# A change to a kernel

A Trainium2 kernel in raw Bass. Each change is traced through the code before it is run; then its result is given, and at the end why.

## The inputs

From the reference program:

~~~python
D_MODEL = 1024
BATCH = 1
SEQ = 256
DEPTH = 1
N_META = 16
D_MIX = D_MODEL
D_HYENA = D_MIX // 2
D_HGRN = D_MIX - D_HYENA
HYENA_ORDER = 2
SHORT_CONV = 3
FILTER_EMB = 33
FILTER_BANDS = (FILTER_EMB - 1) // 2
FILTER_HIDDEN = 64
DECAY_TARGET = 1e-2
FAST_DECAY_PCT = 0.3
SLOW_DECAY_PCT = 1.5
HGRN_HEAD_DIM = 128
HGRN_HEADS = D_HGRN // HGRN_HEAD_DIM
CHUNK = 64
N_GROUPS = 8
EXPERTS_PER_GROUP = 8
N_EXPERTS = N_GROUPS * EXPERTS_PER_GROUP
TOP_K = 2
D_EXPERT = D_MODEL // 2
MOE_BLOCK = 128
D_HYENA_PROJ = (HYENA_ORDER + 1) * D_HYENA
D_HGRN_PROJ = 5 * D_HGRN
D_IN_PROJ = D_HYENA_PROJ + D_HGRN_PROJ
EPS = 1e-6
DEPTH_2 = 2
N_MEM = 256
N_BRANCH = 5
BRANCH_WIDTH = D_MODEL // 2
N_HEADS = 4
HEAD_DIM = BRANCH_WIDTH // N_HEADS
SB_BLOCK = 128
GMLP_BLOCK = 128
GM_GROUPS = 4
CONV_WIDTH = 4
ROPE_BASE = 10000.0
_first_inputs = second_inputs
_narrow_inputs = second_inputs
_drawn_inputs = setup_inputs
def setup_inputs(seed=0):
    out = dict(first_inputs(seed))
    for name, value in second_inputs(seed + 1).items():
        if name != "x":
            out[name + "_2"] = value
    return out
def setup_inputs(seed=0):
    import zlib
    import numpy as np
    out = dict(_drawn_inputs(seed))
    spreads = {}
    factors = {'lb_bwd': 4.615,
     'b_fgate_2': 26.088,
     'hgrn_norm': 3.975,
     'filt_freq': 3.375,
     'hyena_norm': 2.772,
     'norm_ffn': 3.011}
    for name, (base, spread) in spreads.items():
        noise = np.random.default_rng([zlib.crc32(name.encode()), seed]).standard_normal(out[name].shape)
        drawn = base * np.exp(spread * noise) if base else spread * noise
        out[name] = jnp.asarray(drawn.astype(out[name].dtype))
    for name, factor in factors.items():
        out[name] = (out[name] * factor).astype(out[name].dtype)
    return out
~~~

## The kernel

This version passes the check below. Parts that the changes do not touch are left out, as marked.

~~~python
import math
from contextlib import ExitStack
import numpy as np
import concourse.bass as bass
from concourse import mybir
F32 = mybir.dt.float32
I32 = mybir.dt.int32
ALU = mybir.AluOpType
ACT = mybir.ActivationFunctionType
AX = mybir.AxisListType.X
P = 128
D = 1024
KD = D // P
SEQ = 256
# ... lines 15 to 17 left out
HY = 3 * HALF // P
# ... lines 19 to 29 left out
NE, NG, EPG = 64, 8, 8
CAP = 32
GRP = 4
# ... lines 33 to 35 left out
NH, HD = 4, 128
# ... lines 37 to 61 left out
HEAD_SUMS = ((4, 0), (4, 1), (2, 1), (6, 0))
# ... lines 63 to 71 left out
OUT_BANK = (2, 1, 0, 5, 0, 1, 0, 1)
# ... lines 73 to 92 left out
def shape_constants():
    c = Pack()
    i = np.arange(P)
    c.add("ident", np.eye(P))
    c.add("ones", np.ones((P, P)))
# ... lines 98 to 104 left out
    half = HD // 2
    inv = (np.float32(10000.0) ** (-(np.arange(half, dtype=np.float32) / np.float32(half)))).astype(np.float32)
# ... lines 107 to 130 left out
def filter_constants():
# ... lines 132 to 137 left out
    for j, f in enumerate((cos, sin)):
# ... lines 139 to 142 left out
    for j, f in enumerate((cos, sin)):
# ... lines 144 to 150 left out
    for i, part in enumerate((icos, isin, -icos, isin)):
# ... lines 152 to 195 left out
class Chain:
    def __init__(self, eng, sem):
        self.eng, self.sem, self.base, self.n = eng, sem, 0, 0
    def tick(self, ins):
        self.n += 1
        ins.then_inc(self.sem, 1)
    def link(self, ins):
        self.tick(ins)
        self.eng.wait_ge(self.sem, self.base + self.n)
# ... lines 205 to 209 left out
    def __init__(self, arena, at=0):
        self.arena, self.at = arena, at
# ... lines 212 to 222 left out
def norm_sum(pe, ones, squares, n, out, done):
    for k in range(n):
        last = pe.matmul(out, ones, squares[:, k, :], start=(k == 0), stop=(k == n - 1))
    last.then_inc(done, 1)
def norm_rstd(act, chain, out, total, width, eps, done):
    chain.link(act.activation(out, total, ACT.Ln, bias=eps, scale=1.0 / width))
    act.activation(out, out, ACT.Exp, scale=-0.5).then_inc(done, 1)
def build_program(nc, d, spot):
    with ExitStack() as ctx:
        named = {}
        def sem(name):
            if name not in named:
                named[name] = nc.alloc_semaphore(name)
            return named[name]
        ring = ctx.enter_context(nc.sbuf_tensor("ring", [P, RING, WSLOT], F32))
        arena = ctx.enter_context(nc.sbuf_tensor("arena", [P, SHARED_W], F32))
# ... lines 239 to 241 left out
        ps = ctx.enter_context(nc.psum_tensor("ps", [P, 8, 512], F32))
# ... lines 243 to 260 left out
        ident, ones, eps = C("ident"), C("ones"), C("eps")
# ... lines 262 to 275 left out
        def xr(v):
            return v.rearrange("p a b -> p (a b)")
# ... lines 278 to 287 left out
        class Plan:
            def __init__(self, l, unit_base, job_base):
# ... lines 290 to 292 left out
                for group in groups:
                    for i, n in enumerate(group):
# ... lines 295 to 298 left out
                self.unit_at = {n: unit_base + i for i, n in enumerate(names)}
# ... lines 300 to 390 left out
        gate_sum = xr(post_sq).rearrange("p (k n) -> p k n", n=HALF)
# ... lines 392 to 400 left out
        g21 = xr(rt_k)[:, 0:HALF]
# ... lines 402 to 487 left out
        def layers_pe(pe):
            for plan in plans:
# ... lines 490 to 494 left out
                def strip(name, s, lhs=an):
# ... lines 496 to 506 left out
                def on_tokens(name, m, lhs=an):
# ... lines 508 to 517 left out
                def project(name, lhs=an):
# ... lines 519 to 529 left out
                last = pe.matmul(ps[:, 3, 0:SEQ], ones, an[:, 0, :], start=True, stop=True)
                if l == 0:
                    last = pe.matmul(ps[:, 3, SEQ:2 * SEQ], ones, post_sq[:, 0, :], start=True, stop=True)
# ... lines 533 to 535 left out
                for m in range(2):
                    last = pe.matmul(ps[:, 2, m:m + 1], rstd[0:1, m * P:(m + 1) * P], ones[0:1, 0:1], start=True, stop=True)
# ... lines 538 to 544 left out
                def causal_sum(out, lhs, weights):
                    pe.matmul(out, lhs(0), weights[:, 0:SEQ], start=True, stop=False, skip_group_check=True)
                    return pe.matmul(out[:, P:SEQ], lhs(1), weights[:, SEQ:3 * P], start=False, stop=True, skip_group_check=True)
# ... lines 548 to 562 left out
                for hd in range(NH):
# ... lines 564 to 567 left out
                    bank = ps[:, 4 + hd % 2, :]
                    pe.matmul(bank[:, 0:3 * P], C("notbefore"), sb_sp, start=True, stop=False, skip_group_check=True)
                    pe.matmul(bank[:, P:SEQ], ones, sb_sp[:, SEQ:3 * P], start=False, stop=True, skip_group_check=True).then_inc(sem("sr_ps"), 1)
# ... lines 571 to 586 left out
                for hd in range(NH):
# ... lines 588 to 593 left out
                    for st in range(2):
                        for mt in range(2):
                            last = pe.transpose(ps[:, 4 + hd % 2, mt * SEQ + st * P:mt * SEQ + (st + 1) * P],
                                                xa_l[:, hd % 2, st, mt * P:(mt + 1) * P], ident)
# ... lines 598 to 608 left out
                for k in range(KD // 2):
                    for half in range(2):
                        for gate in range(2):
                            at = FG * (2 * half + gate)
                            last = pe.matmul(ps[at:at + FG, 2, 0:SEQ], w_if[:, 2 * k + half, FG * gate:FG * (gate + 1)], an[:, 2 * k + half, :],
# ... lines 614 to 618 left out
                for tt in range(2):
                    last = pe.matmul(ps[:, 3, 4 * tt:4 * tt + 4], ml_g[0:4, 0, tt * P:(tt + 1) * P], ident[0:4, 0:4], start=True, stop=True)
# ... lines 621 to 633 left out
                for hd in range(NH):
# ... lines 635 to 641 left out
                    causal_sum(ps[:, 4 + hd % 2, SEQ:2 * SEQ], lambda kt: ones, ml_w[:, hd % 2, :]).then_inc(sem("mo_ps"), 1)
                    strip("rt_k", hd)
                def head_var(tag, at):
                    w(f"{tag}_sq", NH, NH)
                    for i in range(2):
                        last = pe.matmul(ps[:, at + i, :], mean_of, xr(hn_sq[:, 2 * i:2 * i + 2, :]), start=True, stop=True)
# ... lines 648 to 673 left out
                def product(bank, lhs, rhs, first, done):
                    n = lhs.shape[1]
                    for k in range(n):
                        last = pe.matmul(ps[:, bank, :], lhs[:, k, :], rhs[:, k, :], start=(first and k == 0), stop=(k == n - 1), skip_group_check=True)
                    last.then_inc(sem(done), 1)
                def turn(tt, half, bank):
                    for c in range(4):
                        at = half * HALF + c * P
                        last = pe.transpose(ps[:, bank, c * P:(c + 1) * P], merged[:, tt, at:at + P], ident)
                    last.then_inc(sem("turn_ps"), 1)
                G, U, Q = 7 * NBR, 3 * NBR, 4 * NBR
                x11, x12, x21, x22 = quarters(an)
# ... lines 686 to 754 left out
                def out_rows(i, rows):
                    t = unit_slot(plan.out_unit + i // 4).rearrange("p (s k m) -> p s k m", s=4, k=KD)
                    bank, first, ends = OUT_BANK[i], rows[0] in (0, 4) and (i >= 4 or rows[0] == 4), rows[-1] == KD - 1 if i >= 4 else rows[-1] == 3
                    for k in rows:
                        last = pe.matmul(ps[:, bank, 0:SEQ], t[:, i % 4, k, :], turned[:, k, :], start=(first and k == rows[0]),
                                         stop=(ends and k == rows[-1]), skip_group_check=True)
# ... lines 761 to 780 left out
                pe.matmul(ps[:, 2, 0:SEQ], ones, post_sq[:, 0, :], start=True, stop=False)
                w("post_sq", KD, KD)
                pe.matmul(ps[:, 2, 0:SEQ], ones, post_sq[:, KD - 1, :], start=False, stop=True).then_inc(sem("ss_post"), 1)
        def layers_act(act):
# ... lines 785 to 787 left out
            for plan in plans:
# ... lines 789 to 791 left out
                def take(name, i, dst, scale=None):
# ... lines 793 to 797 left out
                    ins = act.copy(dst, src) if scale is None else act.mul(dst, src, scale)
                    ins.then_inc(sem(f"job_out{j % 2}"), 1)
# ... lines 800 to 803 left out
                if l == 0:
                    for k in range(KD):
                        act.activation(an[:, k, :], x_tok[:, k, :], ACT.Square, scale=P1("norm_final", k)).then_inc(sem("sq_pre"), 1)
                        act.activation(post_sq[:, k, :], x_tok[:, k, :], ACT.Square).then_inc(sem("sq_last"), 1)
                else:
                    for k in range(KD):
                        act.wait_ge(sem("x_out"), ((l - 1) * KD + k) // 2 + 1)
                        act.mul(x_gain[:, k, :], x_tok[:, k, :], P2(l, "norm_pre", k)).then_inc(sem("x_gain"), 1)
                        act.activation(an[:, k, :], x_tok[:, k, :], ACT.Square).then_inc(sem("sq_pre"), 1)
                for dst, name in ((w_if, "w_if"), (gm_ws, "gm_ws")):
                    act.dma_start(xr(dst), d[name][l]).then_inc(sem("in_layer"), 16)
                act.dma_start(xr(gm_rows), d["gm_rows"][l].partition_broadcast(P)).then_inc(sem("in_rows"), 16)
# ... lines 816 to 824 left out
                for m in range(2):
                    j = job("gm_v", m)
                    job_done(act, j)
                    ins = act.activation(gm_v[:, m, :], ps[:, bank_of("gm_v", j), :], ACT.Gelu_apprx_tanh, scale=pre_col[:, m:m + 1])
                    ins.then_inc(sem(f"job_out{j % 2}"), 1)
# ... lines 830 to 839 left out
                def sb_softplus(hd):
# ... lines 841 to 847 left out
                    act.activation(sb_sp, sb_sp, ACT.Ln, bias=ones[:, 0:1]).then_inc(sem("sb_ln"), 1)
# ... lines 849 to 867 left out
                for hd in range(NH):
                    take("ml_q", hd, wide[:, hd, 3:3 + SEQ])
                    w("xt_ps", NH, hd + 1)
                    act.copy(xr(xa_t[:, hd % 2]), ps[:, 4 + hd % 2, :]).then_inc(sem("xa_t"), 1)
# ... lines 872 to 878 left out
                link(act.activation(wide_flat, wide_flat, ACT.Ln, bias=ones[:, 0:1]))
# ... lines 880 to 883 left out
                act.activation(ml_g[0:4, 2, :], ml_g[0:4, 2, :], ACT.Ln, bias=ones[0:4, 0:1]).then_inc(sem("mg_l"), 1)
                take("ml_v", 1, ml_v[:, 1, :])
                for i in range(4):
# ... lines 887 to 889 left out
                    if i == 2:
                        w("ml_rows_out", 16, 16)
                        act.dma_start(xr(ml_all), ml_rows_out[l].rearrange("a b -> (a b)").partition_broadcast(P)).then_inc(sem("in_ml_all"), 16)
# ... lines 893 to 914 left out
                def head_rstd(tag, at):
                    w(f"{tag}_var", 1, 1)
                    link(act.activation(xr(hn_r), ps[:, at:at + 2, :].rearrange("p a b -> p (a b)"), ACT.Ln, bias=eps))
                    act.activation(xr(hn_r), xr(hn_r), ACT.Exp, scale=-0.5).then_inc(sem(f"{tag}_r"), 1)
                unit_evacuated(act, plan, "rt_q")
                unit_evacuated(act, plan, "rt_k")
                for half in range(2):
                    act.dma_start(xr(rt_turned)[64 * half:64 * half + 64, :], rt_qk[64 - 64 * half:128 - 64 * half, :]).then_inc(sem("in_turned"), 16)
# ... lines 923 to 928 left out
                act.activation(xr(gm_u), xr(gm_u), ACT.Gelu_apprx_tanh).then_inc(sem("gm_gelu"), 1)
# ... lines 930 to 936 left out
                def sigmoid(b, i, tile):
                    w("gate_m", Q, 4 * b + i + 1)
                    link(act.activation(tile, tile, ACT.Ln, bias=ones[:, 0:1]))
                    act.activation(tile, tile, ACT.Exp, scale=-1.0).then_inc(sem("gate_r"), 1)
                def turn(i, tt, half, bank):
                    w("turn_ps", 4, i + 1)
                    act.copy(turned[:, 4 * half:4 * half + 4, tt * P:(tt + 1) * P], ps[:, bank, :].rearrange("p (c t) -> p c t", t=P)).then_inc(sem("turned"), 1)
# ... lines 944 to 988 left out
        def layers_dve(dve):
            vc = Chain(dve, sem("dve_layer_chain"))
            link, tick = vc.link, vc.tick
            link(dve.tensor_scalar(mean_of, ones, 1.0 / P, None, ALU.mult))
            for plan in plans:
# ... lines 994 to 1016 left out
                for k in range(1, KD):
                    w("sq_pre", KD, k + 1)
                    ins = dve.tensor_tensor(an[:, 0, :], an[:, 0, :], an[:, k, :], ALU.add)
                    if k < KD - 1 or l == 0:
                        link(ins)
                    else:
                        ins.then_inc(sem("pre_sum"), 1)
                if l == 0:
                    dve.scalar_tensor_tensor(an[:, 0, :], post_sq[:, 0, :], EPS, an[:, 0, :], ALU.mult, ALU.add).then_inc(sem("pre_sum"), 1)
                w("pre_r", 1, 1)
                for k in range(KD):
                    dve.tensor_tensor(an[:, k, :], x_gain[:, k, :], rstd[:, 0:SEQ], ALU.mult).then_inc(sem("pre_n"), 1)
# ... lines 1029 to 1083 left out
                def convolve(name, hd):
# ... lines 1085 to 1088 left out
                    for t in range(1, 4):
                        ins = dve.scalar_tensor_tensor(dst, wide[:, i, t:t + SEQ], P2(l, tap, 4 * t + hd), dst, ALU.mult, ALU.add)
                        if i == 7 and t == 3:
                            ins.then_inc(sem("ml_conv"), 1)
                        else:
                            link(ins)
# ... lines 1095 to 1113 left out
                tick(dve.tensor_tensor(xr(ml_q), xr(ml_q), wide_flat[:, 0:4 * SEQ], ALU.mult))
                link(dve.scalar_tensor_tensor(xr(ml_k), xr(ml_k), SCALE, wide_flat[:, 4 * SEQ:8 * SEQ], ALU.mult, ALU.mult))
# ... lines 1116 to 1164 left out
                def head_scale(src, tag, y, done):
                    w(f"{tag}_r", 1, 1)
                    link(dve.tensor_tensor(xr(src), xr(src), xr(hn_r), ALU.mult))
                    dve.tensor_tensor(xr(y), xr(y), xr(src), ALU.mult).then_inc(sem(done), 1)
# ... lines 1169 to 1171 left out
                for i in range(4):
                    t, qk = (v.rearrange("p (h t) -> p h t", t=SEQ)[:, 2 * i:2 * i + 2, :] for v in (xr(rt_turned), rt_qk))
# ... lines 1174 to 1226 left out
                def add_product(b, i, tile, bank, product, copied, done):
                    w(product, G, 7 * b + (2, 4, 7)[i])
                    w(copied, U, 3 * b + (1, 3, 2)[i])
                    dve.tensor_tensor(tile, ps[:, bank, :], tile, ALU.add).then_inc(sem(done), 1)
# ... lines 1231 to 1233 left out
                def gather(b, i, out, g, u):
# ... lines 1235 to 1247 left out
                    ins = dve.tensor_tensor(tile, src, g, ALU.mult)
                    if i == 2:
                        ins.then_inc(sem("up_x"), 1)
                        w("up_x", NBR, b + 1)
                    else:
                        link(ins)
                    w("merged", Q, 4 * b - 3 + i)
                    dve.tensor_tensor(out, out, tile, ALU.add).then_inc(sem("merged"), 1)
                operand_sums(an, x_sum, "x_s", (4, 0))
# ... lines 1257 to 1271 left out
                for b in range(NBR):
# ... lines 1273 to 1286 left out
                    if b == 0:
# ... lines 1288 to 1290 left out
                        dve.tensor_tensor(xr(y_all[:, 2]), xr(y_all[:, 2]), xr(gm_u), ALU.mult).then_inc(sem("gm_y"), 1)
# ... lines 1292 to 1307 left out
                for i in range(1, KD - 1):
                    w("post_sq", KD, i + 1)
                    ins = dve.tensor_tensor(post_sq[:, 0, :], post_sq[:, 0, :], post_sq[:, i, :], ALU.add)
                    if i < KD - 2:
                        link(ins)
                    else:
                        ins.then_inc(sem("post_sum"), 1)
# ... lines 1315 to 1369 left out
        mem_sq = [spectra[:, i, 2:4, :].rearrange("p a b -> p (a b)").rearrange("p (a b) -> p a b", b=SEQ) for i in range(2)]
        out_sq = xr(conv[:, 4:HY, :])[:, 0:KD * SEQ].rearrange("p (a b) -> p a b", b=SEQ)
        x_tok = h[:, :, META:T]
        an = a[:, :, 0:SEQ]
# ... lines 1374 to 1387 left out
        def _(sp):
            sp.dma_start(xr(h[:, 0:4, :]), d["h"][:, 0:4 * T]).then_inc(sem("in_h0"), 16)
            sp.dma_start(param1, d["param1"]).then_inc(sem("in_param1"), 16)
            first = ring[:, SLOT1[0], :].rearrange("p (s n) -> p s n", s=4)
            for i in range(4):
                sp.dma_start(first[:, i, :], d["w_first"][UNIT_ORDER[0]][:, i * KD * P:(i + 1) * KD * P]).then_inc(sem(f"w1_raw{i}"), 16)
                if i == 0:
                    sp.dma_start(xr(h[:, 4:KD, :]), d["h"][:, 4 * T:KD * T]).then_inc(sem("in_h1"), 16)
# ... lines 1396 to 1398 left out
            for u, unit in enumerate(UNIT_ORDER):
                if u == 0:
                    sp.dma_start(fw3[0:64, :, :], d["filt_w3"].rearrange("k (a b) -> k a b", b=HALF)).then_inc(sem("in_w3"), 16)
                    sp.dma_start(xr(window), d["features"][:, TZ:TZ + 3 * HALF]).then_inc(sem("in_w3"), 16)
# ... lines 1403 to 1440 left out
            sp.wait_ge(sem("ss_ffn"), 1)
# ... lines 1442 to 1467 left out
        def _(pe):
# ... lines 1469 to 1520 left out
            for o in range(2):
                bank = [spectrum_bank(o, i) for i in range(5)]
                for i in range(4):
                    if o == 1 and i >= 1:
                        pe.wait_ge(sem("odd_part"), 1) if i == 2 else pe.wait_ge(sem("spectrum"), 2 if i == 1 else 4)
                    pe.matmul(ps[:, bank[i], :], basis[:, i, :], filt[:, i % 2, 2 * (i // 2) + o, :], start=True, stop=False)
                for i in range(4):
                    last = pe.matmul(ps[:, bank[i], :], tail_basis[32 * i:32 * i + 32, :], filt[32 * i:32 * i + 32, 2, 2 * (i // 2) + o, :],
# ... lines 1529 to 1532 left out
                for tt in range(3):
                    rows = P if tt < 2 else 32
                    for i, sine in enumerate((0, 1, 1, 0)):
                        last = pe.matmul(ps[32 * i:32 * i + 32, bank[4], :], rest_basis[0:rows, sine, tt, :],
                                         filt[0:rows, tt, 2 * sine + o, :], start=(tt == 0), stop=(tt == 2))
                last.then_inc(sem("spectrum_ps"), 1)
            def conv_stage(n):
                o, k = n // 8, n % 8
                if k == 0:
# ... lines 1542 to 1545 left out
                    for tt in range(2):
                        for c in range(4):
                            last = pe.transpose(ps[:, TURN_BANK[tt], c * P:(c + 1) * P], conv[:, c, tt:2 * P:2], ident)
                        last.then_inc(sem("zt_ps"), 1)
                    for c in range(4):
                        for i in range(4):
                            last = pe.matmul(ps[32 * i:32 * i + 32, TURN_BANK[2], c * P:(c + 1) * P], conv[:, c, TAIL_AT:T], ident, start=True, stop=True)
# ... lines 1553 to 1565 left out
                elif k == 3:
                    pe.wait_ge(sem("yf"), 3 * o + 1)
                    for tt in range(3):
                        rows = P if tt < 2 else 32
                        for i, sine in enumerate((0, 0, 1, 1)):
# ... lines 1571 to 1573 left out
                else:
# ... lines 1575 to 1578 left out
                    for i in range(2):
                        for part in range(2):
                            pe.matmul(ps[:, BACK_BANK[c], i * FOLD:(i + 1) * FOLD], uf[:, i, part, c * P:(c + 1) * P], back_basis[:, i, part, :],
                                      start=(i == 0 and part == 0), stop=False, skip_group_check=True)
                    last = pe.matmul(ps[:, BACK_BANK[c], 0:T], y_rest[:, c * P:(c + 1) * P], irest, start=False, stop=True, skip_group_check=True)
# ... lines 1584 to 1589 left out
            for c in range(NCH):
# ... lines 1591 to 1594 left out
                for hd in range(NH):
                    last = pe.transpose(ps[0:CHH, VT_BANK[c], hd * P:(hd + 1) * P], hg[:, 12 + hd, c * CHH:(c + 1) * CHH], ident)
                last.then_inc(sem("vt_ps"), 1)
            def head_sum(hd):
                bank, half = HEAD_SUMS[hd]
                pe.wait_ge(sem("sq_head"), hd + 1)
                pe.matmul(ps[:, bank, half * SEQ:(half + 1) * SEQ], ones, head_sq[:, hd, :], start=True, stop=True).then_inc(sem("ss_head"), 1)
            def between(it, i):
                kind, n = BETWEEN[2 * it + i]
                if kind == "conv":
                    conv_stage(n)
                elif kind == "strip":
                    strip(n)
            def mixed(k):
                return conv[:, k, META:T] if k < 4 else hg[:, k - 4, META:T]
            for it in range(2 * NH):
                hd, bwd = it // 2, it % 2
                b = it % 2
                out = 1
                pe.wait_ge(sem("scan_in"), it + 1)
                if it >= 1:
                    pe.wait_ge(sem("scores"), it)
                    pe.wait_ge(sem("keys_t"), it)
                if it == 0:
                    pe.wait_ge(sem("vt"), 1)
                for c in range(NCH):
                    last = pe.matmul(ps[0:CHH, 6, c * CHH:(c + 1) * CHH], f_kk[:, b, c * CHH:(c + 1) * CHH],
                                     f_q[:, b, c * CHH:(c + 1) * CHH], start=(c == 0), stop=(c == NCH - 1), skip_group_check=True)
                last.then_inc(sem("scores_ps"), 1)
                if it == 0:
                    pe.wait_ge(sem("vt"), 2)
                for i in range(NCH - 1):
                    c = i + bwd
                    last = pe.transpose(ps[0:CHH, 7, i * P:(i + 1) * P], f_kk[:, b, c * CHH:(c + 1) * CHH], ident)
                last.then_inc(sem("keys_ps"), 1)
                if it == 0:
                    pe.wait_ge(sem("vt"), NCH)
                between(it, 0)
                pe.wait_ge(sem("keys_t"), it + 1)
                if it >= 1:
                    pe.wait_ge(sem("state"), it)
                for i in range(NCH - 1):
                    c = i + bwd
                    last = pe.matmul(ps[:, 0, i * P:(i + 1) * P], kd_t[0:CHH, i, :], vt[c][0:CHH, hd * P:(hd + 1) * P],
                                     start=(i == 0), stop=(i == NCH - 2), skip_group_check=True)
                last.then_inc(sem("state_ps"), 1)
                between(it, 1)
                if it == 2 * NH - 1:
# ... lines 1643 to 1652 stand in the diff
                    pe.wait_ge(sem("head"), hd)
                for c in range(NCH):
                    last = pe.matmul(ps[:, out, c * CHH:(c + 1) * CHH], vt[c][0:CHH, hd * P:(hd + 1) * P],
                                     sc_m[0:CHH, b, c * CHH:(c + 1) * CHH], start=(c == 0 and not bwd), stop=False, skip_group_check=True)
                    if c != (NCH - 1 if bwd else 0):
                        i = c if bwd else c - 1
                        last = pe.matmul(ps[:, out, c * CHH:(c + 1) * CHH], states[:, b, i * P:(i + 1) * P],
                                         f_q[:, b, c * CHH:(c + 1) * CHH], start=False, stop=False, skip_group_check=True)
                last.then_inc(sem("scan_ps"), 1)
                if it == 5:
                    pe.wait_ge(sem("z"), 10)
                    head_sum(0)
                    head_sum(1)
            w_out = [weights(STRIPS + n) for n in range(KD)]
            pe.wait_ge(sem("mixed_hy"), 4)
            pe.wait_ge(sem("mixed_hg"), NH - 1)
            for n in range(4):
                for k in range(KD - 1):
                    pe.matmul(ps[:, 4 + n // 2, n % 2 * SEQ:(n % 2 + 1) * SEQ], w_out[n][:, k, :], mixed(k),
                              start=(k == 0 and n % 2 == 0), stop=False, skip_group_check=True)
                if n == 0:
                    head_sum(NH - 1)
            pe.wait_ge(sem("mixed_hg"), NH)
            pe.sem_inc(sem("unit_free"), 4)
            for n in range(4):
                pe.matmul(ps[:, 4 + n // 2, n % 2 * SEQ:(n % 2 + 1) * SEQ], w_out[n][:, KD - 1, :], mixed(KD - 1),
                          start=False, stop=(n % 2 == 1), skip_group_check=True).then_inc(sem("strip"), 1)
            def route(c):
                pe.wait_ge(sem("gained"), c + 1)
                for tt in range(2):
                    last = pe.matmul(ps[:, 2, tt * (NG + NE):(tt + 1) * (NG + NE)], an[:, c, tt * P:(tt + 1) * P], router[:, c, :],
# ... lines 1684 to 1699 stand in the diff
                for k in range(KD):
                    last = pe.matmul(ps[:, n % 2, 0:SEQ], w_out[n][:, k, :], mixed(k), start=(k == 0), stop=(k == KD - 1))
                last.then_inc(sem("strip"), 1)
                if n == 5:
                    pe.wait_ge(sem("in_router"), 16)
                    pe.wait_ge(sem("rstd_mem"), 1)
                    for c in range(4):
                        route(c)
                if n == 6:
                    route(4)
                if n == 7:
# ... lines 1711 to 1716 stand in the diff
            pe.matmul(ps[:, 7, NE:2 * NE], ones, chosen[:, 0, :], start=True, stop=False)
            pe.matmul(ps[:, 7, NE:2 * NE], C("before"), chosen[:, 1, :], start=False, stop=True)
            pe.matmul(ps[:, 7, 2 * NE:3 * NE], ones, chosen[:, 0, :], start=True, stop=False)
            pe.matmul(ps[:, 7, 2 * NE:3 * NE], ones, chosen[:, 1, :], start=False, stop=True).then_inc(sem("slots_ps"), 1)
            def scatter(it, q):
                pe.wait_ge(sem("y_slot"), 4 * it + q + 1)
                for k in (2 * q, 2 * q + 1):
                    last = pe.matmul(ps[:, 4 + q, (k % 2) * SEQ:(k % 2 + 1) * SEQ], y_slot[:, k * P:(k + 1) * P], back,
                                     start=True, stop=True)
                last.then_inc(sem("scatter_ps"), 1)
            def expert_weights(it, v, first):
                s = FIRST_SLOT.get(v) if first else (v + 2) % RING
                if not first:
                    pe.wait_ge(sem(f"w2_in{s // 2 * 2}"), it * 32 + (v // RING + 1) * 16)
                elif v == 3:
                    pe.wait_ge(sem("spot_in"), 16)
                    return spot_w
                elif v == 11:
                    pe.wait_ge(sem("early_in"), 16)
                    pe.sem_inc(sem("w2_in0"), 16)
                    return early[:, :]
                else:
                    pe.wait_ge(sem(f"w2_in{s}"), 32 if v >= 7 else 16)
                return ring[:, s, :]
            def expert_group(it, mem_job=None):
                if mem_job == 0:
                    pe.wait_ge(sem("xn"), 4)
                    pe.wait_ge(sem("first_hot"), 1)
                else:
                    pe.wait_ge(sem("onehot"), it + 1)
                    pe.wait_ge(sem("scattered"), 4 * it)
                for k in range(KD):
                    for tt in range(2):
                        last = pe.matmul(ps[:, 4 + k // 4, (k % 4) * P:(k % 4 + 1) * P], xn[:, tt, k * P:(k + 1) * P],
                                         onehot[:, tt, :], start=(tt == 0), stop=(tt == 1))
                last.then_inc(sem("gather_ps"), 1)
                if mem_job == 0:
                    pe.wait_ge(sem("onehot"), 1)
                for tt in range(2):
                    last = pe.transpose(ps[:, 7, tt * P:(tt + 1) * P], weighted[:, tt, :], ident)
                last.then_inc(sem("back_ps"), 1)
                for v in range(8):
                    if v in (0, 2):
                        pe.wait_ge(sem("xg"), 2 * it + 1 + v // 2)
                    w = expert_weights(it, v, mem_job == 0).rearrange("p (k e n) -> p k e n", k=2, n=FE)
                    for k in range(2):
                        for e in range(GRP):
                            last = pe.matmul(ps[CAP * e:CAP * (e + 1), v // 4, :], xg[:, (v % 4) * 2 + k, CAP * e:CAP * (e + 1)],
                                             w[:, k, e, :], start=(v % 4 == 0 and k == 0), stop=(v % 4 == 3 and k == 1))
                    last.then_inc(sem("unit_free"), 1)
                    if v == 3 and mem_job is not None:
# ... lines 1768 to 1770 left out
                        tokens = an if l else mem_t0
# ... lines 1772 to 1782 left out
                for c in range(FE // P):
                    last = pe.transpose(ps[:, 6, c * P:(c + 1) * P], mid[:, c * P:(c + 1) * P], ident)
# ... lines 1785 to 1804 left out
        def _(act):
# ... lines 1806 to 1835 left out
            for n in range(RAW, WOVEN + 1):
# ... lines 1837 to 1842 left out
                if n == LEAD:
# ... lines 1844 to 1850 left out
                    act.activation(xr(rope), xr(rope), ACT.Sin).then_inc(sem("rope"), 1)
# ... lines 1852 to 1873 left out
            def head_rstd(hd):
                act.wait_ge(sem("ss_head"), hd + 1)
                bank, half = HEAD_SUMS[hd]
                norm_rstd(act, ac, head_sq[:, hd, :], ps[:, bank, half * SEQ:(half + 1) * SEQ], P, eps, sem("rstd_head"))
# ... lines 1878 to 1896 left out
            for it in range(2 * NH):
# ... lines 1898 to 1902 left out
                act.copy(xr(kd_t[0:CHH]), ps[0:CHH, 7, 0:(NCH - 1) * P]).then_inc(sem("keys_t"), 1)
# ... lines 1904 to 1908 left out
                if it == 4:
                    act.wait_ge(sem("yf"), 6)
                    act.dma_start(xr(mem_first), d["mem"]).then_inc(sem("in_mem"), 16)
                    act.dma_start(xr(router), d["router"]).then_inc(sem("in_router"), 16)
                if it >= 6:
                    act.wait_ge(sem("in_mem"), 16)
                    act.activation(mem_sq[it - 6], mem_first[:, 4 * (it - 6):4 * (it - 5), :], ACT.Square).then_inc(sem("sq_mem"), 1)
# ... lines 1916 to 1930 left out
            act.wait_ge(sem("ss_mem"), 1)
            norm_rstd(act, ac, hn_mem, ps[:, 7, 0:SEQ], D, eps, sem("rstd_mem"))
            for c in range(KD):
# ... lines 1934 to 1937 left out
                act.activation(out_sq[:, c, :], x_tok[:, c, :], ACT.Square).then_inc(sem("sq_ffn"), 1)
            act.wait_ge(sem("ss_ffn"), 1)
            norm_rstd(act, ac, tok_col, ps[:, 7, 0:2], D, eps, sem("tok_col"))
            act.wait_ge(sem("tok_col"), 1)
            for n, bank in enumerate((3, 6, 4, 5)):
                tt, half = n % 2, n // 2
                act.wait_ge(sem("xn_ps"), n + 1)
                act.activation(xn[:, tt, half * 512:(half + 1) * 512], ps[:, bank, :], ACT.Copy, scale=tok_col[:, tt:tt + 1]).then_inc(sem("xn"), 1)
# ... lines 1946 to 1949 left out
            for k in range(KD):
                act.activation(an[:, k, :], mem_first[:, k, :], ACT.Copy, scale=P2(1, "mem_norm", k)).then_inc(sem("mem_t1"), 1)
            def expert_group(it, mem_job=None):
# ... lines 1953 to 1964 left out
                act.copy(xr(mid_t), ps[:, 6, :]).then_inc(sem("mid_t"), 1)
# ... lines 1966 to 1972 left out
        def _(dve):
            vc = Chain(dve, sem("dve_chain"))
# ... lines 1975 to 2009 left out
            for k in range(1, KD):
                dve.wait_ge(sem("squares"), k + 1)
                ins = dve.tensor_tensor(sum_sq, a[:, 0, :] if k == 1 else sum_sq, a[:, k, :], ALU.add)
                if k < KD - 1:
                    link(ins)
                else:
                    ins.then_inc(sem("sq_mix"), 1)
# ... lines 2017 to 2146 left out
                link(dve.tensor_tensor(r3, c3, c3[:, :, mid_at:mid_at + 1].to_broadcast([P, NCH, CHH]), ALU.subtract))
                from_chunk, to_chunk = (slice(1, NCH), slice(0, NCH - 1)) if bwd else (slice(0, NCH - 1), slice(1, NCH))
                dve.tensor_tensor(decay[:, b, :], r3[:, from_chunk, end_at], c3[:, to_chunk, mid_at], ALU.add).then_inc(sem("cum"), 1)
            def scan_inputs(it):
                hd, bwd, b = it // 2, it % 2, it % 2
                dve.wait_ge(sem("scan_exp"), 3 * it + 3)
                tick(dve.scalar_tensor_tensor(f_q[:, b, :], hg[:, hd, :], lb[:, bwd, 2, hd:hd + 1], f_q[:, b, :], ALU.mult, ALU.mult))
                dve.scalar_tensor_tensor(f_kk[:, b, :], hg[:, 4 + 4 * bwd + hd, :], -1.0, f_kk[:, b, :], ALU.add, ALU.mult).then_inc(sem("scan_in"), 1)
            for n in range(LEAD, WOVEN):
                if n < 20:
                    gate_strip(n)
                if n == 20:
                    decays(0)
                if n == 22:
                    scan_inputs(0)
                if n % 2:
                    conv_stage((n - LEAD) // 2)
                if n in (11, 13):
                    product(0, (n - 11) // 2)
            def save_head(it):
                hd = it // 2
                dve.wait_ge(sem("scan_ps"), it + 1)
                dve.tensor_copy(hg[:, 4 + hd, :], ps[:, 1, 0:T]).then_inc(sem("head"), 1)
            def head_scale(hd):
                dve.wait_ge(sem("rstd_head"), hd + 1)
                o = hg[:, 4 + hd, META:T]
                link(dve.scalar_tensor_tensor(o, o, P1("hgrn_norm", hd), head_sq[:, hd, :], ALU.mult, ALU.mult))
                dve.tensor_tensor(hg[:, hd, META:T], o, hg[:, 16 + hd, META:T], ALU.mult).then_inc(sem("mixed_hg"), 1)
            def between(it, i):
                kind, n = BETWEEN[2 * it + i]
                if kind == "conv":
                    conv_stage(n)
                elif kind == "strip" and strip_of(n) < HY:
                    short_conv(strip_of(n))
                elif kind == "strip":
                    late_evacuated(dve, n)
                    c = strip_of(n) - 28
                    e = sig[:, c % 2, :]
                    link(dve.tensor_scalar(e, e, 1.0, None, ALU.add))
                    link(dve.reciprocal(e, e))
                    dve.tensor_tensor(hg[:, 16 + c, :], hg[:, 16 + c, :], e, ALU.mult).then_inc(sem("gate"), 1)
            short_conv(LEAD)
            for it in range(2 * NH):
                b = it % 2
                dve.wait_ge(sem("scores_ps"), it + 1)
                mask = C("anticausal" if it % 2 else "causal", CHH).unsqueeze(1).to_broadcast([CHH, NCH, CHH])
                dve.tensor_tensor(sc_m[0:CHH, b, :].rearrange("p (c t) -> p c t", t=CHH), ps[0:CHH, 6, 0:T].rearrange("p (c t) -> p c t", t=CHH),
                                  mask, ALU.mult).then_inc(sem("scores"), 1)
                if it in (2, 4, 6):
# ... lines 2196 to 2202 stand in the diff
                u = ps[:, 0, :].rearrange("p (c n) -> p c n", n=P)
                dec = decay[:, b, :]
                chunks = range(NCH - 2, -1, -1) if it % 2 else range(NCH - 1)
                for n, i in enumerate(chunks):
                    if n == 0:
                        link(dve.tensor_scalar(st[:, i, :], u[:, i, :], dec[:, i:i + 1], None, ALU.mult))
                    else:
                        link(dve.tensor_tensor(st[:, i, :], st[:, chunks[n - 1], :], u[:, i, :], ALU.add))
                        ins = dve.tensor_scalar(st[:, i, :], st[:, i, :], dec[:, i:i + 1], None, ALU.mult)
                        if n < NCH - 2:
                            link(ins)
                        else:
# ... lines 2215 to 2221 stand in the diff
                    product(1, it - 1)
                if it == 6:
                    head_scale(0)
                    head_scale(1)
            dve.wait_ge(sem("gate"), NH)
            dve.wait_ge(sem("z"), 12)
            dve.wait_ge(sem("rstd_hy"), 1)
            for c in range(4):
                dve.scalar_tensor_tensor(conv[:, c, META:T], conv[:, c, META:T], P1("hyena_norm", c), rstd[:, 0:SEQ], ALU.mult, ALU.mult).then_inc(sem("mixed_hy"), 1)
# ... lines 2231 to 2237 stand in the diff
                job_evacuated(dve, WOVEN + c)
                dve.tensor_scalar(an[:, c, :], x_tok[:, c, :], P1("norm_ffn", c), None, ALU.mult).then_inc(sem("gained"), 1)
                if c == 3:
                    dve.wait_ge(sem("rstd_mem"), 1)
                    dve.wait_ge(sem("in_mem"), 16)
                    dve.wait_ge(sem("in_param2"), 16 * LAYERS)
                if 3 <= c < 7:
                    m = mem_first[:, 2 * c - 6:2 * c - 4, :]
                    dve.tensor_tensor(m, m, hn_mem.unsqueeze(1).to_broadcast([P, 2, SEQ]), ALU.mult).then_inc(sem("mem_hat"), 1)
            def sm(i, n=8):
                return small[:, 2 * i:2 * i + 2, 0:n]
            def bc(v, n):
                return v.to_broadcast([P, 2, n])
            def first_of(below, hot):
                link(dve.scalar_tensor_tensor(t1, below, 0.0, eight, ALU.is_ge, ALU.mult))
                link(dve.tensor_reduce(first, t1, AX, ALU.min))
                link(dve.tensor_tensor(hot, t1, bc(first, 8), ALU.is_equal))
            eight = C("eight").unsqueeze(1).to_broadcast([P, 2, 8])
            g_below, g_hot, e_sel, e1_hot, e2_hot, t1, e2_below = (sm(i) for i in (2, 3, 4, 5, 6, 8, 9))
            g_max, e1_max, second, first = (sm(i, 1) for i in (0, 1, 7, 10))
            total, w1, w2 = small[:, 22:24, 0:1], small[:, 22:24, 1:2], small[:, 22:24, 2:3]
            dve.wait_ge(sem("logits_ps"), 1)
            logits = ps[:, 2, 0:2 * (NG + NE)].rearrange("p (t n) -> p t n", t=2)
# ... lines 2261 to 2266 stand in the diff
            for tt in range(2):
                (link if tt else tick)(dve.tensor_reduce(e_sel[:, tt, :], pick[:, tt, :].rearrange("p (g e) -> p e g", g=NG), AX, ALU.add))
            link(dve.tensor_reduce(e1_max, e_sel, AX, ALU.max))
            link(dve.tensor_tensor(e_sel, e_sel, bc(e1_max, 8), ALU.subtract))
            first_of(e_sel, e1_hot)
            link(dve.scalar_tensor_tensor(e_sel, e1_hot, -BIG, e_sel, ALU.mult, ALU.add))
            link(dve.tensor_reduce(second, e_sel, AX, ALU.max))
            dve.tensor_tensor(e2_below, e_sel, bc(second, 8), ALU.subtract).then_inc(sem("route_arg"), 1)
            dve.wait_ge(sem("route_arg"), 1)
            first_of(e2_below, e2_hot)
            def spread(out, per_expert):
                for tt in range(2):
                    ins = dve.tensor_tensor(out[:, tt, :].rearrange("p (g e) -> p g e", g=NG), g_hot[:, tt, :].unsqueeze(2).to_broadcast([P, NG, EPG]),
                                            per_expert[:, tt, :].unsqueeze(1).to_broadcast([P, NG, EPG]), ALU.mult)
                    (link if tt else tick)(ins)
            link(dve.tensor_tensor(t1, e1_hot, e2_hot, ALU.add))
            spread(chosen, t1)
            dve.nop().then_inc(sem("chosen"), 1)
            dve.wait_ge(sem("slots_ps"), 1)
            link(dve.scalar_tensor_tensor(xr(slot_of), ps[:, 7, 0:2 * NE], 1.0, xr(chosen), ALU.add, ALU.mult))
            link(dve.tensor_scalar(xr(slot_of), xr(slot_of), -1.0, None, ALU.add))
            slots = C("slots").unsqueeze(1).to_broadcast([P, GRP, CAP])
            def hot(tt):
                return onehot[:, tt, :].rearrange("p (e s) -> p e s", e=GRP)
            def of_group(v, tt, g):
                return v[:, tt, bass.ds(g * GRP, GRP)].unsqueeze(2).to_broadcast([P, GRP, CAP])
            tick(dve.tensor_reduce(first[:, 0, :], ps[:, 7, 2 * NE:3 * NE], AX, ALU.max))
            for tt in range(2):
                (link if tt else tick)(dve.tensor_tensor(hot(tt), slots, of_group(slot_of, tt, 0), ALU.is_equal))
            dve.nop().then_inc(sem("first_hot"), 1)
            dve.wait_ge(sem("route_exp"), 4)
            link(dve.tensor_reduce(total, sm(2), AX, ALU.add))
            link(dve.tensor_scalar(w1, second, 1.0, None, ALU.add))
            link(dve.tensor_tensor(w1, w1, total, ALU.mult))
            link(dve.reciprocal(w1, w1))
            link(dve.tensor_tensor(w2, w1, second, ALU.mult))
            link(dve.tensor_tensor(e1_hot, e1_hot, bc(w1, 8), ALU.mult))
            link(dve.tensor_tensor(e2_hot, e2_hot, bc(w2, 8), ALU.mult))
            link(dve.tensor_tensor(e1_hot, e1_hot, e2_hot, ALU.add))
            spread(pick, e1_hot)
            for tt in range(2):
                ins = dve.tensor_tensor(weighted[:, tt, :].rearrange("p (e s) -> p e s", e=GRP), hot(tt), of_group(pick, tt, 0), ALU.mult)
            ins.then_inc(sem("onehot"), 1)
            link(dve.tensor_scalar(first[:, 0, :], first[:, 0, :], 1.0 / CAP, 0.5 - 0.5 / CAP, ALU.mult, ALU.add))
            link(dve.tensor_scalar(first[:, 0, :], first[:, 0, :], MAGIC, -MAGIC, ALU.add, ALU.add))
            dve.tensor_copy(rounds[:, 0:1], first[:, 0, :]).then_inc(sem("rounds"), 1)
            dve.wait_ge(sem("rounds"), 1)
            n_rounds = dve.value_load(rounds[0:1, 0:1], min_val=1, max_val=SEQ // CAP)
            mc = Chain(dve, sem("expert_chain"))
            per = 4
            with dve.Fori(0, n_rounds) as r:
                with dve.Fori(0, NGRP) as g:
# ... lines 2319 to 2322 left out
                    for j in range(2):
                        dve.tensor_copy(xr(xg[:, 4 * j:4 * j + 4, :]), ps[:, 4 + j, :]).then_inc(sem("xg"), 1)
# ... lines 2325 to 2328 left out
                    for tt in range(2):
                        ins = dve.tensor_tensor(weighted[:, tt, :].rearrange("p (e s) -> p e s", e=GRP), hot(tt), of_group(pick, tt, following), ALU.mult)
                    ins.then_inc(sem("onehot"), 1)
# ... lines 2332 to 2351 left out
                dve.tensor_scalar(xr(slot_of), xr(slot_of), -float(CAP), None, ALU.add).then_inc(sem("round_end"), 1)
# ... lines 2353 to 2378 left out
def expert_units(gate, up, down):
    out = np.empty((NGRP, 12, P, WSLOT), np.float32)
    for i, w in enumerate((gate, up)):
# ... lines 2382 to 2384 left out
def layout(a):
# ... lines 2386 to 2405 left out
    column.update({f"sb_{n}": i * w for i, n in enumerate("qkvz")})
    column.update({f"ml_{n}": ml + i * w for i, n in enumerate("qkvoz")})
    column.update({f"gm_{n}": gm + i * w for i, n in enumerate("uvz")})
    column.update({f"rt_{n}": rt + i * w for i, n in enumerate("qkvz")})
# ... lines 2410 to 2449 left out
~~~

## The check

Each version is built for the chip and then run in the instruction-level simulator with its race detector on. The run must end, and the outputs must be finite and agree with the reference within bounds. A version can fail by a data race, a semaphore race, a deadlock, NaN or inf, wrong values, a read of memory that it has not written, or a refusal by the build. The simulator fills memory that was never written with NaN and refuses most reads of bytes that still belong to an earlier tile. The race detector takes semaphore waits and drains, with what follows from them, as order. Queue order serves between TensorE's matmuls and transposes, except in the row-tile case below; on another engine it does not order a compute instruction's write after an earlier compute instruction's read, whatever the distance. It also counts as data races, when nothing orders them, two engines on one PSUM bank and 32-partition quadrant, reads included; two matmuls from different row tiles of one tiling mode into one bank and quadrant; and two Pool instructions in which different Q7 cores both read or both write the same 16 partitions, the cores being counted from each operand's start partition. A wait on an engine's compute instruction covers its earlier compute instructions. Most reads of SBUF or PSUM bytes last written under another tensor's name are refused, padding included.

## Change 1, to the kernel above

~~~diff
--- before.py
+++ after.py
@@ -1643,10 +1643,6 @@
                     pe.wait_ge(sem("sq_hy"), 1)
                     norm_sum(pe, ones, hyena_sq, 4, ps[:, 2, 0:SEQ], sem("ss_hy"))
                     head_sum(2)
-                    pe.wait_ge(sem("sq_mem"), 2)
-                    for k in range(KD):
-                        last = pe.matmul(ps[:, 7, 0:SEQ], ones, mem_sq[k // 4][:, k % 4, :], start=(k == 0), stop=(k == KD - 1))
-                    last.then_inc(sem("ss_mem"), 1)
                 pe.wait_ge(sem("scores"), it + 1)
                 pe.wait_ge(sem("state"), it + 1)
                 if hd >= 1 and not bwd:
@@ -1684,16 +1680,22 @@
                                      start=(c == 0 and tt == 0), stop=(c == KD - 1), skip_group_check=True)
                 if c == KD - 1:
                     last.then_inc(sem("logits_ps"), 1)
-                for tt in range(2):
-                    last = pe.transpose(ps[:, (3, 6, 4, 5)[c // 4 * 2 + tt], c % 4 * P:(c % 4 + 1) * P], an[:, c, tt * P:(tt + 1) * P], ident)
-                    if c % 4 == 3:
-                        last.then_inc(sem("xn_ps"), 1)
-                pe.wait_ge(sem("sq_ffn"), c + 1)
-                for tt in range(2):
-                    last = pe.matmul(ps[:, 7, tt:tt + 1], out_sq[:, c, tt * P:(tt + 1) * P], ones[:, 0:1],
-                                     start=(c == 0 and tt == 0), stop=(c == KD - 1), skip_group_check=True)
-                if c == KD - 1:
-                    last.then_inc(sem("ss_ffn"), 1)
+            def token_squares():
+                pe.wait_ge(sem("sum_ffn"), 1)
+                pe.wait_ge(sem("sq_ffn"), KD)
+                for c in (0, KD - 1):
+                    for tt in range(2):
+                        last = pe.matmul(ps[:, 7, tt:tt + 1], out_sq[:, c, tt * P:(tt + 1) * P], ones[:, 0:1],
+                                         start=(c == 0 and tt == 0), stop=(c == KD - 1), skip_group_check=True)
+                last.then_inc(sem("ss_ffn"), 1)
+            def tokens_turned():
+                for n, bank in enumerate((3, 6, 4, 5)):
+                    tt, half = n % 2, n // 2
+                    for c in range(4):
+                        last = pe.transpose(ps[:, bank, c * P:(c + 1) * P], an[:, 4 * half + c, tt * P:(tt + 1) * P], ident)
+                    last.then_inc(sem("xn_ps"), 1)
+            pe.wait_ge(sem("sum_mem"), 1)
+            pe.matmul(ps[:, 7, 0:SEQ], ones, mem_sq[0][:, 0, :], start=True, stop=True).then_inc(sem("ss_mem"), 1)
             for n in range(4, KD):
                 if n >= 6:
                     job_evacuated(pe, WOVEN + n - 2)
@@ -1711,6 +1713,8 @@
                     for c in range(5, KD):
                         route(c)
                     pe.sem_inc(sem("unit_free"), 2)
+            token_squares()
+            tokens_turned()
             pe.wait_ge(sem("chosen"), 1)
             pe.wait_ge(sem("tok_col"), 1)
             pe.matmul(ps[:, 7, 0:NE], C("before"), chosen[:, 0, :], start=True, stop=True)
@@ -2196,7 +2200,7 @@
                     save_head(it - 1)
                 if it < 2 * NH - 1:
                     decays(it + 1)
-                if it < 4 or it == 7:
+                if it < 4:
                     between(it, 0)
                 dve.wait_ge(sem("state_ps"), it + 1)
                 st = states[:, b, :].rearrange("p (c n) -> p c n", n=P)
@@ -2215,7 +2219,7 @@
                             ins.then_inc(sem("state"), 1)
                 if it < 2 * NH - 1:
                     scan_inputs(it + 1)
-                if 4 <= it < 7:
+                if 4 <= it:
                     between(it, 0)
                 between(it, 1)
                 if it in (1, 2):
@@ -2231,7 +2235,18 @@
             head_scale(2)
             save_head(2 * NH - 1)
             head_scale(NH - 1)
+            dve.wait_ge(sem("sq_mem"), 2)
+            link(dve.tensor_tensor(xr(mem_sq[0]), xr(mem_sq[0]), xr(mem_sq[1]), ALU.add))
+            link(dve.tensor_tensor(xr(mem_sq[0][:, 0:2, :]), xr(mem_sq[0][:, 0:2, :]), xr(mem_sq[0][:, 2:4, :]), ALU.add))
+            dve.tensor_tensor(mem_sq[0][:, 0, :], mem_sq[0][:, 0, :], mem_sq[0][:, 1, :], ALU.add).then_inc(sem("sum_mem"), 1)
             for c in range(KD):
+                if c >= 2:
+                    dve.wait_ge(sem("sq_ffn"), c)
+                    ins = dve.tensor_tensor(out_sq[:, 0, :], out_sq[:, 0, :], out_sq[:, c - 1, :], ALU.add)
+                    if c < KD - 1:
+                        link(ins)
+                    else:
+                        ins.then_inc(sem("sum_ffn"), 1)
                 dve.wait_ge(sem("strip"), STRIPS + ((c | 1) if c < 4 else c) + 1)
                 out = ps[:, 4 + c // 2, c % 2 * SEQ:(c % 2 + 1) * SEQ] if c < 4 else ps[:, c % 2, 0:SEQ]
                 dve.tensor_tensor(h[:, c, META:T], h[:, c, META:T], out, ALU.add).then_inc(sem(f"strip_out{c % 2}"), 1)
@@ -2261,6 +2276,7 @@
             lg, le = logits[:, :, 0:NG], logits[:, :, NG:NG + NE]
             link(dve.tensor_reduce(g_max, lg, AX, ALU.max))
             link(dve.tensor_tensor(g_below, lg, bc(g_max, 8), ALU.subtract))
+            dve.wait_ge(sem("ss_ffn"), 1)
             first_of(g_below, g_hot)
             link(dve.tensor_tensor(pick.rearrange("p t (g e) -> p t g e", g=NG), le.rearrange("p t (g e) -> p t g e", g=NG),
                                    g_hot.unsqueeze(3).to_broadcast([P, 2, NG, EPG]), ALU.mult))
~~~

### Trace

1. The hunks in order.
 - PE, it == 7: drops the `sq_mem` wait, eight matmuls into bank 7 and `ss_mem`.
 - PE `route`: loses its transposes (banks 3, 6, 4, 5; `xn_ps`) and its token squares (bank 7; `ss_ffn`). `token_squares` and `tokens_turned` are defined. One `ss_mem` matmul over `mem_sq[0][:, 0, :]` follows a `sum_mem` wait.
 - PE, after the n loop: calls both functions.
 - DVE scan, two hunks: `between(7, 0)` moves behind the state chain.
 - DVE after `head_scale(NH - 1)`: three adds over `mem_sq`, `sum_mem`; in the c loop six adds into `out_sq[:, 0, :]`, `sum_ffn`.
 - DVE routing: a new wait `ss_ffn` >= 1 before `first_of`.

2. Memory sum, values. `mem_sq[i]` views `spectra[:, i, 2:4, :]` as four rows of 256 per partition. The first add gives rows r0+r4, r1+r5, r2+r6, r3+r7. The second, on 512 columns, gives row 0 = r0+r2+r4+r6 and row 1 the odd ones. The third puts all eight in row 0. The ones matmul then sums over partitions, equal to the removed eight products. The first two adds are linked, so each later read is behind a wait. All operands are fp32 in SBUF with start partition 0, so neither the quadrant rule nor a PSUM input rule is touched.

3. Who writes these rows first? ACT does: `if it >= 6` squares into `mem_sq[it - 6]`, two increments, and DVE waits for `sq_mem` 2. Could a conv product still read `spectra`? ACT waited for `yf` 6 at it 4, and this write is unchanged.

4. Bank 7 around the new matmul. Its last scan user is the it 7 transpose, copied by ACT with `keys_t` 8; PE waited `keys_t` >= it + 1 = 8 before. Next, ACT reads `ps[:, 7, 0:SEQ]` after `ss_mem`, and `rstd_mem` comes from the Exp behind the linked Ln. PE waits `rstd_mem` at n == 5, well before `token_squares` writes bank 7. After that PE waits `tok_col` before `ps[:, 7, 0:NE]`. No bank conflict.

5. Can `sum_mem` close a cycle? PE needs it before strip n = 4. DVE reaches it after `head_scale(3)`, which needs `rstd_head` 4, thus `ss_head` 4, given by `head_sum(NH - 1)` at n == 0, earlier on PE. The ACT side, `head_rstd(3)`, sits in omitted lines. If it stood behind `act.wait_ge(sem("ss_mem"), 1)`, ACT would wait for PE, PE for DVE, DVE for ACT. The printed part shows the `ss_mem` wait followed directly by the norm and the per-c loop, and lines 1916 to 1930 ahead of it have room for the last head. Nothing printed puts the head behind the wait. This stays an unseen order, not a finding.

6. The DVE c loop. c = 0, 1: no addition. c = 2: wait `sq_ffn` 2 (squares 0 and 1), row 0 += row 1, linked. c = 4: wait 4, row 0 += row 3. c = 7: wait 7, row 0 += row 6, `sum_ffn` 1. Row 0 then holds 0 to 6; PE adds row 7 itself after `sq_ffn` 8. No row is missed or doubled.

7. Does waiting for `sq_ffn` c at step c deadlock? Square c - 1 needs x_tok row c - 1, written by DVE at step c - 1 and signalled by `strip_out`. ACT enters its loop after `rstd_mem`, behind `ss_mem`, behind `sum_mem`, which DVE gave before the loop. At c = 6 DVE needs `sq_ffn` 6 and strip n = 6; PE gives that strip after `route(0..3)`, needing `gained` 4, and the evacuation of strip 4, both already passed by DVE. At c = 7, square 6 needs only step 6. No cycle in the printed lines.

8. `token_squares` flags: c = 0, tt = 0 starts and clears the bank's bits; c = 0, tt = 1 finds column 1 clear and overwrites; the c = 7 pair accumulates. The Trainium skill (PSUM) gives exactly this: add where the bit is set, overwrite where clear. All four are full-height matmuls, so no row tiles mix. The values are the same sums.

9. `tokens_turned`: n = 0 is tt 0, half 0, bank 3; n = 1 tt 1, half 0, bank 6; n = 2 tt 0, half 1, bank 4; n = 3 tt 1, half 1, bank 5. ACT reads `enumerate((3, 6, 4, 5))` with the same tt and half, at `xn_ps` n + 1. Previously the order of increments was also 3, 6, 4, 5. ACT reads bank 3 while PE writes 6: different banks. Were banks 4 and 5 drained? DVE read them at c < 4 before `gained` 4, and PE has waited `gained` 8. Bank 6 held the last head sum, read by ACT before `rstd_head` 4, before `mixed_hg` 4, which PE waited for.

10. The transposes now come after `ss_ffn`, where it formerly covered them. Who may overwrite `an` on `ss_ffn` alone? ACT's `an` writes (`mem_t1`) follow its waits up to `xn_ps` 4, after which all sixteen transposes have completed, since PE matmuls complete in program order. ACT's `xn` writes are now only behind `ss_ffn` and `xn_ps` n + 1 while PE reads `an`. Yet `xn` is read in `expert_group` after ACT fills `an` with memory tokens, and `tokens = an if l` is used inside that same group, so the two are live together and should not share bytes. SP has a `ss_ffn` wait at line 1441 whose later DMAs are omitted; their destinations cannot be tested.

11. DVE routing after `logits_ps`. Formerly `logits_ps` 1 implied the squares of rows 0 to 6 had been read; now row 0 is read later. If `pick` or another scratch shares bytes with `out_sq`, the new `ss_ffn` wait precedes `first_of` and `pick`, closing it. The earlier writes are `g_max` and `g_below` in `small`. Against the transposes of `an`, the same scratch would have to share `an`'s bytes; the placement lines are omitted. DVE waiting there cannot hang: `ss_ffn` needs `gained` 8, `sum_ffn` 1 and `sq_ffn` 8, all given without any DVE action past the wait.

12. The moved `between(7, 0)`. PE runs its own `between(7, 0)` before `state_ps` 8, then `between(7, 1)` after. DVE now waits `state_ps` 8 first. PE's first half would have to need DVE's matching half for a cycle; at it 4 to 6 DVE's half is also behind `state_ps`, and there PE's half n feeds DVE's half n. PE's second half comes after `state_ps` 8 is issued, so DVE can reach its own first half. PE waits `state` 8 afterwards, and DVE gives it earlier now. `sq_hy` is waited for after `state_ps`. The content of `BETWEEN[14]` is omitted, but either kind fits this pattern.

13. Same-engine hazards: the `out_sq` adds are linked up to c = 6, and the c = 7 result is next touched by PE behind `sum_ffn`. The `mem_sq` third add is next read behind `sum_mem`. The removed waits leave no consumer unsignalled: `ss_mem`, `ss_ffn` and `xn_ps` still reach 1, 1 and 4.

14. Weighing: no printed line yields a fault. The riskiest new access is PE's late read of `an` in `tokens_turned`, closed for ACT by its `xn_ps` waits, and the in-place `out_sq` row 0, closed by `sum_ffn` and DVE's `ss_ffn` wait. A race through omitted placements or SP's DMAs is the main remaining chance; a hang through ACT's omitted order is second. The forecast is a pass.

Verdict before the run: it passes the check (chance of passing: 77 in 100).

### Result

The version passed the check. It also gave the right result on a Trainium2 chip.

## Why change 1 passed

A near version failed with a data race:

~~~text
RaceCondition: Single-core race (core 0)
WRITE(arena) without proper synchronization with prior op READ(arena) which is PE instruction #693, but this WRITE is only synchronized with PE instructions through #692.
Prior Instruction I-1157 :  PE Matmult wait:S[sq_ffn]>=8 out=[dt.float32@ps_set+3584:[[4096, 128], [1, 1]]] in=[dt.float32@arena_set+128:[[28300, 128], [1, 1]], dt.float32@arena_set+9738:[[28300, 128], [1, 128]]] start_tensor_calc=True stop_tensor_calc=False tile_size=(128, 128) tile_position=(0, 0) 
[cut]
~~~

From that version to this one:

~~~diff
--- before.py
+++ after.py
@@ -2277,4 +2277,5 @@
             link(dve.tensor_reduce(g_max, lg, AX, ALU.max))
             link(dve.tensor_tensor(g_below, lg, bc(g_max, 8), ALU.subtract))
+            dve.wait_ge(sem("ss_ffn"), 1)
             first_of(g_below, g_hot)
             link(dve.tensor_tensor(pick.rearrange("p t (g e) -> p t g e", g=NG), le.rearrange("p t (g e) -> p t g e", g=NG),
~~~

The change moves the token-square matmuls behind the last `route` matmul, which carries `logits_ps`. DVE waits for `logits_ps` and starts routing, so that wait no longer covers PE's read of `out_sq[:, 0, :]`. The added `dve.wait_ge(sem("ss_ffn"), 1)` does: `ss_ffn` sits on the last of the four square matmuls, and a wait on an engine's compute instruction covers its earlier compute instructions (the check's rule).

The near version lacks only that line. Its message names PE #693, I-1157, a matmul with `wait:S[sq_ffn]>=8`, `start_tensor_calc=True` and a 128-column arena operand. This is the c = 0, tt = 0 product of `token_squares`. The arena write is synchronized only through #692, which fits the final `route` matmul behind `logits_ps`. The message does not name the writer. It is likely the `pick` product, or a write in `first_of`, since both follow the missing wait; the placement is not printed.

Before change 1, `route(0)` issued the row 0 squares ahead of the `logits_ps` matmul, so the same DVE wait covered them. `g_max` and `g_below` are still written before the new wait, and the detector accepts them. The wait closes no cycle, because PE's squares need `gained`, `sum_ffn` and `sq_ffn`, all of which come without DVE passing it.

The trace in hindsight. The forecast was right. Step 11 decided it: it saw that `logits_ps` had covered rows 0 to 6, that row 0 is now read later, and that the `ss_ffn` wait precedes `first_of` and `pick`. The near version confirms that this overlap is real rather than hypothetical. Steps 5, 7, 10 and 12 leaned on left-out lines: ACT's order around `head_rstd`, its squares loop, SP's transfers after `ss_ffn`, and `BETWEEN`. The pass settles that none of these hangs or races in the simulator. It also settles step 11's doubt about `an`: the transposes come after `ss_ffn`, so the new wait does not cover them, and the detector still found no race between them and the routing writes ahead of DVE's `slots_ps` wait. Which routing write shares row 0's bytes stays open.

To carry over. When matmuls are moved behind the one that signals a semaphore, list every wait on that semaphore that also protected the operands of the moved matmuls, and check that a later signal now stands before the first write that may reuse those bytes.
